# A change to a kernel

A Trainium2 kernel in raw Bass for eight cores. Each change is traced through the code before it is run; then its result is given, and at the end why.

## The inputs

From the reference program:

~~~python
D_MODEL = 1024
BATCH = 16
SEQ = 2048
DEPTH = 2
DEC_BATCH = 128
DEC_SEQ = 8
HEAD_DIM = 64
N_HEADS = D_MODEL // 128
KV_HEADS = N_HEADS // 4
Q_W = N_HEADS * HEAD_DIM
KV_W = KV_HEADS * HEAD_DIM
WINDOW = 128
CHUNK = 128
GM_GROUPS = 4
GM_W = D_MODEL // 2
GM_GW = GM_W // GM_GROUPS
SC_W = D_MODEL // 2
CONV_W = 3
D_FF = 2816
N_BRANCH = 3
IN_COLS = Q_W + 2 * KV_W + 2 * GM_W + 3 * SC_W
ALPHA = (2.0 * DEPTH) ** 0.25
BETA = (8.0 * DEPTH) ** -0.25
LN_EPS = 1e-5
def setup_inputs(seed: int = 0) -> dict:
    key = jax.random.key(seed)
    ks = iter(jax.random.split(key, 32))
    def nrm(shape, scale):
        return jax.random.normal(next(ks), shape, jnp.float32) * scale
    L, D = DEPTH, D_MODEL
    return {
        "x_prompt": nrm((BATCH, SEQ, D), 1.0),
        "x_sample": nrm((DEC_BATCH, DEC_SEQ, D), 1.0),
        "cache_k_win": nrm((L, DEC_BATCH, WINDOW, KV_HEADS, HEAD_DIM), 1.0),
        "cache_v_win": nrm((L, DEC_BATCH, WINDOW, KV_HEADS, HEAD_DIM), 1.0),
        "state_mixconv": nrm((L, DEC_BATCH, CONV_W - 1, SC_W), 1.0),
        "state_ffnconv": nrm((L, DEC_BATCH, CONV_W - 1, 2 * D_FF), 1.0),
        "w_in": nrm((L, D, IN_COLS), D ** -0.5),
        "w_gate": nrm((L, D, N_BRANCH * D), D ** -0.5),
        "b_gate": nrm((L, N_BRANCH * D), 0.1),
        "gmlp_ln_g": 1.0 + nrm((L, GM_W), 0.1),
        "gmlp_ln_b": nrm((L, GM_W), 0.1),
        "gmlp_ws": nrm((L, GM_GROUPS, CHUNK, CHUNK), CHUNK ** -0.5),
        "gmlp_bs": 1.0 + nrm((L, GM_GROUPS, CHUNK), 0.1),
        "mixconv_w": nrm((L, CONV_W, SC_W), CONV_W ** -0.5),
        "attn_sinks": nrm((L, N_HEADS), 0.5),
        "p_attn": nrm((L, Q_W, D), BETA * Q_W ** -0.5),
        "p_gmlp": nrm((L, GM_W, D), BETA * GM_W ** -0.5),
        "p_conv": nrm((L, SC_W, D), BETA * SC_W ** -0.5),
        "w_o": nrm((L, D, D), BETA * D ** -0.5),
        "ln1_g": 1.0 + nrm((L, D), 0.1),
        "ln1_b": nrm((L, D), 0.1),
        "w_up": nrm((L, D, 2 * D_FF), D ** -0.5),
        "ffn_conv_w": nrm((L, CONV_W, 2 * D_FF), CONV_W ** -0.5),
        "ffn_conv_b": nrm((L, 2 * D_FF), 0.02),
        "w_down": nrm((L, D_FF, D), BETA * D_FF ** -0.5),
        "ln2_g": 1.0 + nrm((L, D), 0.1),
        "ln2_b": nrm((L, D), 0.1),
    }
~~~

## The kernel

This version passes the check below. Parts that the changes do not touch are left out, as marked.

~~~python
import numpy as np
from contextlib import ExitStack
import concourse.bass as bass
import concourse.mybir as mybir
from concourse.bass_utils import run_bass_kernel_spmd
F32 = mybir.dt.float32
BF16 = mybir.dt.bfloat16
AF = mybir.ActivationFunctionType
ALU = mybir.AluOpType
D = 1024
DFF = 2816
NUP = 44
L = 2
# ... lines 14 to 18 left out
UP_PIECES = [[(0, 2), (2, 2), (4, 2), (6, 2), (8, 2), (10, 1)],
             [(11, 2), (13, 2), (15, 2), (17, 2), (19, 2), (21, 1)]]
# ... lines 21 to 28 left out
    def inc(self, *event):
        self.n += self.step
        assert not self.final or self.table[event] == self.n, event
        self.table[event] = self.n
        return self.sem, self.step
    def after(self, *event):
        if self.final:
            return self.sem, self.table[event]
        return self.sem, self.step
# ... lines 38 to 45 left out
    def wait_ge(self, sem, value):
        if self.seen.get(sem.name, 0) < value:
            self.e.wait_ge(sem, value)
            self.seen[sem.name] = value
class Group:
    def __init__(self, gi, b, g, ngrp):
        self.gi, self.b, self.g = gi, b, g
        self.fold = gi == 0
        self.nt = 9 if self.fold else 8
        self.halves = [(0, 512), (512, 512)] + ([(1024, 128)] if self.fold else [])
        self.nh = len(self.halves)
        self.first = g == 0
        self.last = g == ngrp - 1
        assert not (self.fold and self.last)
        self.state_tile = 8 if self.fold else 7 if self.last else None
        self.state_out = self.state_tile is not None
    def half_of(self, t):
        return t // 4
def mixer_steps(nt):
# ... lines 65 to 83 left out
    while proj or att:
        two = nt == 9 and proj and proj[0][0] == 'gu'
        if proj:
            out.append(proj.pop(0))
# ... lines 88 to 103 stand in the diff
    hs = range(3 if nt == 9 else 2)
    late = [(j, which, h) for h in hs[1:] for j in range(4) for which in 'ag'] if hf == 0 else []
    out = late + [(j, which, h) for j in range(11 if hf else 4, hf * 11 + 10) for which in 'ag' for h in hs]
# ... lines 107 to 118 stand in the diff
    return [early(i) for i in range(8)] + up_rest(nt, hf)
class Prog:
    def __init__(self, nseq, seqlen, table, final):
        self.nseq, self.seqlen = nseq, seqlen
        self.ngrp = seqlen // 1024
# ... lines 124 to 126 left out
        self.groups = []
# ... lines 128 to 130 left out
    def declare(self):
# ... lines 132 to 162 left out
        self.scr = nc.dram_tensor("wscr", [L, N_PIECE, 128, SLOT_EL], BF16, kind="Internal").ap()
# ... lines 164 to 170 left out
        self.mcp = dout("mcp", [L, ns, 2, 512])
        self.fcp = dout("fcp", [L, ns, 2, 2 * DFF])
        self.kws = dout("kws", [L, 16, 128, 128])
        self.vws = dout("vws", [L, 16, 128, 128])
        self.mcs = dout("mcs", [L, 32, 512])
        self.fcs = dout("fcs", [L, 32, 2 * DFF])
        self.gvs = dout("gvs", [L, 128, 512])
    def alloc(self, es):
# ... lines 179 to 182 left out
        self.xT = sb("xT", [128, 8, 1152], BF16)
# ... lines 184 to 199 left out
        self.identf = sb("identf", [128, 128], F32)
        self.identb = sb("identb", [128, 128], BF16)
# ... lines 202 to 210 left out
        self.stg0 = sb("stg0", [128, 256], F32)
        self.stg1 = sb("stg1", [128, 512], F32)
        self.vaugc = sb("vaugc", [128, 16, 2, 65], BF16)
        self.pb = es.enter_context(nc.psum_tensor("pb", [128, 8, 512], F32))
        low = self.macc[:, 0:2, :].rearrange("p a b -> p (a b)").bitcast(BF16)
        high = self.macc[:, 2:4, :].rearrange("p a b -> p (a b)")
        self.kcT = low.rearrange("p (q s) -> p q s", q=16)
# ... lines 218 to 223 stand in the diff
        self.pe_done = count("pe_done")
        self.act_done = count("act_done")
        self.dve_done = count("dve_done")
# ... lines 227 to 229 left out
        self.wd_in = count("wd_in", 16)
        self.wd_saved = [count("wd_saved%d" % i, 16) for i in range(2)]
        self.const_in = count("const_in", 16)
# ... lines 233 to 239 stand in the diff
        self.gln_in = count("gln_in", 16)
        self.ln_in = count("ln_in", 16)
        self.k_cache_in = count("k_cache_in", 16)
# ... lines 243 to 249 left out
        self.st_out = [count("st_out%d" % i, 16) for i in range(2)]
    def make_pieces(self):
        self.pieces = []
        for grp in self.groups:
            for l in range(L):
                first = len(self.pieces)
                def add(parts, pe_event):
                    nel = max(off + k * n for (off, (k, n), _) in parts)
                    self.pieces.append(dict(parts=parts, l=l, pidx=len(self.pieces) - first, nel=nel,
                                            fresh=grp.gi == 0, pe_event=pe_event))
# ... lines 260 to 262 left out
                add(win(C_Q, 512), ('q', gi, l, 3, grp.nh - 1))
                add(win(C_K, 256), ('v', gi, l, grp.nt - 1))
# ... lines 265 to 271 stand in the diff
                    for i in range(3):
                        c0 = i * 1024 + dp * 256
# ... lines 274 to 276 left out
                for ch in range(2):
                    add([(0, (8, 512), self.w_o[l, :, ch * 512:(ch + 1) * 512].rearrange("(k p) c -> p k c", p=128))],
                        ('wo', gi, l, grp.nt - 1))
# ... lines 280 to 286 stand in the diff
                assert len(self.pieces) - first == N_PIECE
# ... lines 288 to 299 left out
    def x_bf16(self, n, t):
        i = (t % (4 if n else 5)) * 2
        return self.tb[:, i:i + 2, :].rearrange("p a b -> p (a b)")
    def sc_tile(self, c, h):
        return self.ffs[:, 4 + c % 2, :] if h == 2 else self.tf[:, 2 + (c % 2) * 2 + h, :]
# ... lines 305 to 311 stand in the diff
        return self.act_done.after(what, *ev)
# ... lines 313 to 317 left out
    def tensor(self, e):
        w = Waits(e)
        pe, act, dve, pool = self.pe_done, self.act_done, self.dve_done, self.pool_done
        xT, ar, pb = self.xT, self.ar, self.pb
        freed = [None] * 8
        used = [0]
        def take(reader, *tile, banks=1):
            used[0] += used[0] % banks
            b = used[0] % 8
            used[0] += banks
            for i in range(b, b + banks):
                if freed[i] is not None:
                    w.wait_ge(*freed[i])
                freed[i] = reader
            self.bank_of[tile] = b
            return pb[:, b, :] if banks == 1 else pb[:, b:b + 2, :].rearrange("p a b -> p (a b)")
        w.wait_ge(*pool.after('identf'))
        def params():
            for l in range(L):
# ... lines 337 to 341 left out
                e.transpose(p[:, 208:212], st[0:4, 256:384], self.identf[0:4, 0:4]).then_inc(*pe.inc('prm', l))
        def gmlp_prep(grp, l):
# ... lines 344 to 349 left out
            if grp.fold:
                w.wait_ge(*dve.after('gws_wide', gi, l))
                p = take(dve.after('wst_s', gi, l), 'wst_s', gi, l)
                for g in range(4):
# ... lines 354 to 360 stand in the diff
            for kc in range(8):
                r = e.matmul(p[:, 0:cols], lhsT=wv[:, kc, c0:c0 + 128], rhs=xT[:, kc, h0:h0 + cols],
# ... lines 363 to 380 left out
        def gmlp_block(grp, l, t):
# ... lines 382 to 385 left out
            u, c0 = 12 + t // 2, (t % 2) * 512
# ... lines 387 to 391 left out
        def cache_prep(grp, l):
            gi = grp.gi
            for q8 in range(2):
# ... lines 395 to 398 left out
                r.then_inc(*pe.inc('kcT', gi, l, q8))
# ... lines 400 to 404 left out
        def mixer(grp, l):
# ... lines 406 to 415 stand in the diff
                elif what == 'k':
# ... lines 417 to 430 left out
            for what, i in mixer_steps(nt):
# ... lines 432 to 447 left out
                elif what == 'sc':
                    w.wait_ge(*self.w_in_slot[n_sc % NSLOT].after(n_sc))
                    feature_major(grp, n_sc, self.wview(n_sc, 0, 8, 512), i * 128, 8, from_x, ('sc', gi, l, i),
                                  [act.after('sc', gi, l, i, h) for h in range(nh)])
                elif what == 'sh':
# ... lines 453 to 459 stand in the diff
                    token_major(ph, 512, grp.state_tile, self.wview(n_sh, 0, 8, 512)).then_inc(*pe.inc('mc', gi, l))
# ... lines 461 to 519 left out
        def sample_cached(grp, l):
# ... lines 521 to 524 left out
            for q in range(16):
                for gI in range(2):
                    col = ((q % 8) * 2 + gI) * 32
# ... lines 528 to 543 left out
        def sample_up(grp, l, j, which, k, wv):
            gi = grp.gi
            j0, nj = (UP_PIECES[0] + UP_PIECES[1])[k]
# ... lines 547 to 557 left out
        def merge(grp, l):
            gi, nt, nh = grp.gi, grp.nt, grp.nh
# ... lines 560 to 577 left out
        def wo(grp, l):
            gi, nt = grp.gi, grp.nt
            n = self.piece(gi, l, 19)
            w.wait_ge(*dve.after('merged', gi, l, 6, grp.nh - 1))
# ... lines 582 to 584 left out
            for t in range(nt):
                p = take(dve.after('x1', gi, l, t), 'wo', gi, l, t, banks=2)
                order = [(ch, kc) for ch in range(2) for kc in range(8)]
# ... lines 588 to 612 stand in the diff
                        token_major(p, nj * 128, grp.state_tile, wv).then_inc(*pe.inc('us', gi, l, j0, part))
            def down(p, hf, t, js):
                for ch in range(2):
                    for jl in js:
                        r = e.matmul(p[:, ch * 512:(ch + 1) * 512], lhsT=ar[:, 11 + jl, t * 128:(t + 1) * 128],
                                     rhs=ar[:, jl, ch * 512:(ch + 1) * 512], start=(jl == 0), stop=(jl == 10))
# ... lines 619 to 626 stand in the diff
                for t in range(nt):
                    p = take(dve.after('x2', gi, l, hf, t), 'dn', gi, l, hf, t, banks=2)
                    if t == 0:
                        w.wait_ge(*pool.after('h', gi, l, hf * 11 + 8, 0))
                        down(p, hf, t, range(9))
# ... lines 632 to 637 stand in the diff
                merge(grp, l)
                wo(grp, l)
                nxt = self.after_layer(grp, l)
# ... lines 641 to 649 left out
    def scalar(self, e):
# ... lines 651 to 653 left out
        def ps(*tile):
            return self.pb[:, self.bank_of.get(tile, 0), :]
# ... lines 656 to 664 left out
        def scale_x(grp, n, t):
            gi = grp.gi
            w.wait_ge(*dve.after('ln', gi, n, t, 'rstd'))
            if self.cast_on_vector(grp, n, t):
                w.wait_ge(*dve.after('xb', gi, n, t))
            e.activation(self.x_tok[:, t, :], self.x_tok[:, t, :], AF.Identity, bias=0.0, scale=self.lnst[:, t % 4, 15:16]).then_inc(
                *act.inc('ln', gi, n, t, 'scaled'))
        def cast_x(grp, n, t):
# ... lines 673 to 680 stand in the diff
            elif what == 's':
# ... lines 682 to 687 stand in the diff
                e.copy(ar[:, unit, h0:h0 + cols], ps(*ev, h)[:, 0:cols]).then_inc(*act.inc(*ev, h))
# ... lines 689 to 692 left out
        def mixer(grp, l):
            gi, nt = grp.gi, grp.nt
# ... lines 695 to 701 stand in the diff
                    w.wait_ge(*pe.after('q', gi, l, c, h))
                    e.copy(ar[:, c, h0:h0 + cols], ps('q', gi, l, c, h)[:, 0:cols]).then_inc(*act.inc('q', gi, l, c, h))
                elif what == 'k':
# ... lines 705 to 710 left out
                    e.copy(self.kT[:, 128 + h0:128 + h0 + cols], ps('k', gi, l, i)[:, 0:cols]).then_inc(*act.inc('k', gi, l, i))
# ... lines 712 to 721 left out
            for what, i in mixer_steps(nt):
                if what == 'gu':
                    evict(grp, 4 + i, 'gu', gi, l, i)
                elif what == 'gv':
                    root('gv', gi, l, i)
                    if i == 8:
                        w.wait_ge(*dve.after('gvn', gi, l, i))
                        e.copy(ar[:, 16, 0:512], self.ffs[:, 0:4, :].rearrange("p a b -> p (a b)")).then_inc(*act.inc('gvn', gi, l, i))
                elif what == 'sb':
                    evict(grp, 8 + i, 'sb', gi, l, i)
                elif what == 'sc':
                    w.wait_ge(*pe.after('sc', gi, l, i))
                    for h, (h0, cols) in enumerate(grp.halves):
# ... lines 735 to 741 stand in the diff
                elif what == 'score':
# ... lines 743 to 761 left out
                elif what == 's1':
                    w.wait_ge(*pe.after('pv0', gi, l))
                    for hq in range(2):
                        for gI in range(2):
                            src = ps('pv0', gi, l, hq)[0:65, 0:512].rearrange("p (q g h t) -> p q g h t", q=8, g=2, h=4)
# ... lines 767 to 797 left out
        def ffn(grp, l):
            gi, nt, nh = grp.gi, grp.nt, grp.nh
# ... lines 800 to 811 left out
            nxt = self.after_layer(grp, l)
            n_up = [0]
            def up(j, which, h):
                n_up[0] += 1
                h0, cols = grp.halves[h]
                col = j if which == 'a' else 22 + j
                w0, w1, w2 = (self.p_fcw(l, k, col) for k in range(3))
                w.wait_ge(*pe.after('up', gi, l, j, which, h))
                p = ps('up', gi, l, j, which, h)
                if j >= 3:
                    w.wait_ge(*pool.after('h', gi, l, j - 3, h))
                elif j == 2 and nxt:
                    w.wait_ge(*pe.after('wst_s' if nxt[0].fold else 'wst', nxt[0].gi, nxt[1]))
                e.activation(self.ff_slot(j, which, h)[:, 0:cols], p[:, 0:cols], AF.Identity,
                             bias=self.p_fcb(l, col), scale=w2).then_inc(*act.inc('tap2', gi, l, j, which, h))
                if h < 2 and not (grp.last and h == 1):
                    if h == 1 and not grp.first:
                        w.wait_ge(*pool.after('edge1', gi, l, j, which, 0))
                    elif h == 0 and not grp.first:
                        w.wait_ge(*pool.after('edge1', gi - 1, l, j, which, 1))
                    edge = self.upc[:, l, col, (grp.g * 2 + h) % 2, :]
# ... lines 833 to 844 stand in the diff
                        w.wait_ge(*self.stage_before['us' + part, gi, l, j0])
                        e.copy(stg[:, 0:nj * 128], ps('us', gi, l, j0, part)[:, 0:nj * 128]).then_inc(
                            *act.inc('us', gi, l, j0, part))
            for hf in range(2):
                if hf == 0:
                    for what, i in steps(UP_ACT9 if grp.fold else UP_ACT):
                        if what == 'i':
                            up(*early(i))
                        else:
                            norm_step(grp, 2 * l + 1, what, i)
                for item in up_rest(nt, hf):
# ... lines 856 to 867 stand in the diff
                merge(grp, l)
                for what, i in steps(WO_ACT9 if grp.fold else WO_ACT):
                    norm_step(grp, 2 * l + 1, what, i)
                ffn(grp, l)
    def vector(self, e):
# ... lines 873 to 875 left out
        def ps(*tile):
            return self.pb[:, self.bank_of.get(tile, 0), :]
# ... lines 878 to 881 left out
        e.tensor_copy(self.identb[:], self.identf[:]).then_inc(*dve.inc('identb'))
# ... lines 883 to 918 left out
        def ln_rows(grp, n, t):
# ... lines 920 to 926 left out
            e.scalar_tensor_tensor(x, x, st[:, 12:13], self.lnbc[:, 0, :], ALU.subtract, ALU.mult).then_inc(*dve.inc('ln', gi, n, t, 'g'))
            inverse('ln', gi, n, t)
# ... lines 929 to 935 stand in the diff
            gi = grp.gi
# ... lines 937 to 974 left out
        def mixer(grp, l):
            gi, nt, nh = grp.gi, grp.nt, grp.nh
# ... lines 977 to 989 left out
            for what, i in mixer_steps(nt):
# ... lines 991 to 1015 left out
                elif what == 'sh':
                    w.wait_ge(*pe.after('sh', gi, l, i))
                    for h, (h0, cols) in enumerate(grp.halves):
                        src = ps('sh', gi, l, i, h)[:, 0:cols]
                        scv = self.sc_tile(i, h)[:, 0:cols]
                        if h < 2:
                            dst = uT[:, i, 2 + h0:2 + h0 + cols]
                        else:
                            dst = self.uTs[:, i, :].rearrange("p (s j) -> p s j", j=10)[:, :, 2:10]
# ... lines 1025 to 1037 stand in the diff
                            w.wait_ge(*self.stage_before['stage1', gi, l])
                        e.tensor_tensor(self.stg1[:, :], ps('mc_h', gi, l)[:, 0:512], tf[:, 2, :], ALU.mult).then_inc(*dve.inc('mc', gi, l))
# ... lines 1040 to 1115 left out
        def wo(grp, l, nxt):
            gi, nt = grp.gi, grp.nt
            w.wait_ge(*dve.so_far())
            for t in range(nt):
# ... lines 1120 to 1125 left out
                e.scalar_tensor_tensor(x, x, ALPHA, ps2('wo', gi, l, t), ALU.mult, ALU.add).then_inc(*dve.inc('x1', gi, l, t))
# ... lines 1127 to 1130 left out
        def taps(grp, l, j, which, h):
            gi = grp.gi
            cols = grp.halves[h][1]
            col = j if which == 'a' else 22 + j
            w0, w1 = self.p_fcw(l, 0, col), self.p_fcw(l, 1, col)
            w.wait_ge(*pe.after('up', gi, l, j, which, h))
            ev = (gi, l, j, which, h)
            p = ps('up', *ev)[:, 0:cols]
# ... lines 1139 to 1146 stand in the diff
            else:
                c0 = c0.rearrange("p (s j) -> p s j", j=8)
                p = p.rearrange("p (s j) -> p s j", j=8)
                cy = ps('up', *ev)[:, 128:160].rearrange("p (s r) -> p s r", r=2)
                e.scalar_tensor_tensor(c0[:, :, 1:8], p[:, :, 0:7], w1, c0[:, :, 1:8], ALU.mult, ALU.add).then_inc(*dve.inc('tap1', *ev))
                w.wait_ge(*dve.after('tap1', *ev))
                e.scalar_tensor_tensor(c0[:, :, 2:8], p[:, :, 0:6], w0, c0[:, :, 2:8], ALU.mult, ALU.add).then_inc(*dve.inc('tap0', *ev))
                w.wait_ge(*dve.after('tap0', *ev))
                e.scalar_tensor_tensor(c0[:, :, 0:1], cy[:, :, 1:2], w1, c0[:, :, 0:1], ALU.mult, ALU.add).then_inc(*dve.inc('past1', *ev))
                w.wait_ge(*dve.after('past1', *ev))
                e.scalar_tensor_tensor(c0[:, :, 0:2], cy[:, :, 0:2], w0, c0[:, :, 0:2], ALU.mult, ALU.add).then_inc(*dve.inc('past0', *ev))
# ... lines 1158 to 1174 left out
        for grp in self.groups:
            for l in range(L):
                mixer(grp, l)
                merge(grp, l)
                nxt = self.after_layer(grp, l)
# ... lines 1180 to 1183 left out
    def pool(self, e):
# ... lines 1185 to 1191 left out
        def load(n):
# ... lines 1193 to 1206 left out
            else:
                src = self.scr[pc['l'], pc['pidx'], :, 0:pc['nel']]
# ... lines 1209 to 1228 left out
        def load_xb(gi, t):
            if gi >= len(self.groups) or t >= self.groups[gi].nt:
# ... lines 1231 to 1240 stand in the diff
        def ln_out(grp, n, t):
# ... lines 1242 to 1270 left out
        for grp in self.groups:
            gi, nh = grp.gi, grp.nh
            for l in range(L):
# ... lines 1274 to 1297 left out
                def product(j, which, h):
# ... lines 1299 to 1301 left out
                    col = j if which == 'a' else 22 + j
                    ev = (gi, l, j, which, h)
                    if h < 2 and not (grp.first and h == 0):
                        c0 = self.ff_slot(j, which, h)
                        edge = self.upc[:, l, col, 1 - (grp.g * 2 + h) % 2, :]
# ... lines 1307 to 1333 left out
    def sync(self, e):
# ... lines 1335 to 1358 left out
        def save_wd(grp, l, hf):
            if grp.gi:
                return
            w.wait_ge(*self.wd_in.after(0, l, hf))
# ... lines 1363 to 1378 stand in the diff
                pg, pl = (gi, l - 1) if l else (gi - 1, L - 1)
                w.wait_ge(*dve.after('merged', pg, pl, 7, self.groups[pg].nh - 1))
# ... lines 1381 to 1396 left out
        def mixer(grp, l):
# ... lines 1398 to 1404 left out
            if grp.state_out:
                w.wait_ge(*act.after('kv_stage', gi, l))
                if not grp.fold:
                    e.dma_start(out=self.kwp[l, grp.b], in_=self.stg0[:, 0:128]).then_inc(*self.kv_out.inc(gi, l, 0))
                    e.dma_start(out=self.vwp[l, grp.b], in_=self.stg0[:, 128:256]).then_inc(*self.kv_out.inc(gi, l, 1))
                else:
                    e.dma_start(out=self.kws[l][:, 120:128, :], in_=self.stg0[:, 0:128]).then_inc(*self.kv_out.inc(gi, l, 0))
                    e.dma_start(out=self.vws[l][:, 120:128, :], in_=self.stg0[:, 128:256]).then_inc(*self.kv_out.inc(gi, l, 1))
# ... lines 1413 to 1416 left out
            if grp.fold:
                w.wait_ge(*dve.after('gvn', gi, l, 8))
# ... lines 1419 to 1432 stand in the diff
            if k >= 12:
                return
            j0, nj = (UP_PIECES[0] + UP_PIECES[1])[k]
            b = k % 3
            if k >= 3:
                j1, nj1 = (UP_PIECES[0] + UP_PIECES[1])[k - 3]
                w.wait_ge(*pe.after('up', 0, l, j1 + nj1 - 1, 'g', 2))
            else:
                w.wait_ge(*dve.after('merged', 0, l, 7, 2))
            for i, which in enumerate('ag'):
                c0 = self.us_column(l, which, j0)
                e.dma_start(out=self.sfst[b * 32:b * 32 + 32, i * nj * 128:(i + 1) * nj * 128],
                            in_=self.sffn[l][:, c0:c0 + nj * 128]).then_inc(*self.sffn_in[b].inc(0, l, k, which))
        def ffn(grp, l):
            gi, nt = grp.gi, grp.nt
# ... lines 1448 to 1479 stand in the diff
                        dst = self.y_p[grp.b, r0:r0 + 128, :] if t < 8 else self.y_s
                        e.dma_start(out=dst, in_=self.x_tok[:, t, :]).then_inc(*self.y_out[t].inc(gi))
                        if nxt and t < 8:
                            w.wait_ge(*self.y_out[t].after(gi))
# ... lines 1484 to 1499 stand in the diff
            gi = grp.gi
            for l in range(L):
                mixer(grp, l)
                if l == 0 and gi == 0:
                    for t in range(9):
                        src = self.xp[0, t * 128:(t + 1) * 128, :] if t < 8 else self.xs
                        e.dma_start(out=self.x_tok[:, t, :], in_=src).then_inc(*self.x_in[t].inc('x', 0))
# ... lines 1507 to 1509 left out
                    save(n + i + NSLOT)
# ... lines 1511 to 1518 stand in the diff
                if grp.fold:
# ... lines 1520 to 1525 left out
    def stage_order(self):
        self.stage_before = {}
        last0 = last1 = None
        for grp in self.groups:
# ... lines 1530 to 1549 stand in the diff
        with ExitStack() as es:
# ... lines 1551 to 1648 left out
~~~

## The check

Each version is built for the chip and then run in the instruction-level simulator with its race detector on. The run must end, and the outputs must be finite and agree with the reference within bounds. A version can fail by a data race, a semaphore race, a deadlock, NaN or inf, wrong values, a read of memory that it has not written, or a refusal by the build. The simulator fills memory that was never written with NaN and refuses most reads of bytes that still belong to an earlier tile. The race detector takes semaphore waits and drains, with what follows from them, as order. Queue order serves between TensorE's matmuls and transposes, except in the row-tile case below; on another engine it does not order a compute instruction's write after an earlier compute instruction's read, whatever the distance. It also counts as data races, when nothing orders them, two engines on one PSUM bank and 32-partition quadrant, reads included; two matmuls from different row tiles of one tiling mode into one bank and quadrant; and two Pool instructions in which different Q7 cores both read or both write the same 16 partitions, the cores being counted from each operand's start partition. A wait on an engine's compute instruction covers its earlier compute instructions. Most reads of SBUF or PSUM bytes last written under another tensor's name are refused, padding included.

## Change 1, to the kernel above

~~~diff
--- before.py
+++ after.py
@@ -88,16 +88,21 @@
         for _ in range(min(len(att), 2 if two else 1)):
             out.append(att.pop(0))
     return out
-WO_ACT = 'r0 s0 r1 s1 c0 r2 s2 c1 r3 s3 c2 r4 c3 s4 r5 s5 c4 r6 s6'
-UP_ACT = 'i0 r7 c5 i1 c6 i2 s7 i3 i4 i5 i6 i7'
-DN_ACT = 'r0 s0 r1 s1 c0 r2 s2 c1 r3 s3 c2 r4 c3 s4 r5 s5 c4 r6 s6'
-QKV_PE = 'q0 q1 q2 q3 k0 v0 v1 v2 v3'
-QKV_ACT = 'q0 c5 r7 q1 c6 q2 s7 q3 k0'
-END_ACT = 'r0 s0 r1 s1 r2 s2 r3 s3 r4 s4 r5 s5 r6 s6 r7 s7'
-WO_ACT9 = WO_ACT + ' c5 r7 s7 c6 r8'
-UP_ACT9 = 'i0 c7 i1 s8 i2 i3 i4 i5 i6 i7'
-DN_ACT9 = DN_ACT + ' c5 r7 s7 c6 r8'
-QKV_ACT9 = 'q0 q1 c7 q2 s8 q3 k0'
+WO_ACT = 'r0 s0 r1 s1 c0 r2 s2 c1 e0 r3 s3 c2 e1 r4 c3 s4 e2 r5 e3 s5'
+UP_PE = 'i0 i1 T4 i2 T5 i3 i4 T6 i5 T7 i6 i7'
+UP_ACT = 'i0 c4 r6 e4 s6 r7 c5 i1 e5 i2 c6 e6 s7 i3 e7 i4 i5 i6 i7'
+DN_ACT = 'r0 s0 r1 s1 c0 r2 s2 e0 c1 r3 s3 e1 c2 r4 s4 e2 c3 r5 s5 e3 c4 r6 s6'
+QKV_PE = 'q0 q1 T5 q2 q3 T6 k0 T7 v0 v1 v2 v3'
+QKV_ACT = 'e4 q0 c5 r7 q1 e5 q2 c6 s7 q3 e6 k0 e7'
+END_ACT = 'r0 s0 e0 r1 s1 e1 r2 s2 e2 r3 s3 e3 r4 s4 e4 r5 s5 e5 r6 s6 e6 e7 r7 s7'
+WO_ACT9 = WO_ACT + ' c4 r6 s6 e4'
+UP_PE9 = 'i0 i1 T5 i2 T6 i3 i4 T7 i5 T8 i6 i7'
+UP_ACT9 = 'i0 c5 r7 e5 s7 r8 c6 i1 e6 i2 c7 e7 s8 i3 e8 i4 i5 i6 i7'
+DN_ACT9 = DN_ACT + ' e4 c5 r7 s7'
+QKV_PE9 = 'q0 q1 T6 q2 q3 T7 k0 T8 v0 v1 v2 v3'
+QKV_ACT9 = 'e5 q0 c6 r8 q1 e6 q2 c7 s8 q3 e7 k0 e8'
+END_ACT9 = END_ACT + ' r8 s8'
+FIRST = 'T0 T1 T2 T3 q0 q1 q2 q3 k0 v0 v1 v2 v3 T4 T5 T6 T7 q4 q5 q6 q7 k1 v4 v5 v6 v7 T8 q8 q9 q10 q11 k2 v8'
 def steps(text):
     return [(x[0], int(x[1:])) for x in text.split()]
 def up_rest(nt, hf):
@@ -107,12 +112,14 @@
     return out + [(hf * 11 + 10, which, h) for h in hs for which in 'ag']
 def early(i):
     return i // 2, 'ag'[i % 2], 0
-def qkv_order(nt, act, fresh):
-    first = QKV_PE
-    if act and not fresh:
-        first = QKV_ACT9 if nt == 9 else QKV_ACT
+def qkv_order(grp, l, act):
+    if grp.gi == 0 and l == 0:
+        return steps(FIRST.replace('T', 'e') if act else FIRST)
+    first = (QKV_ACT9 if act else QKV_PE9) if grp.nt == 9 else QKV_ACT if act else QKV_PE
+    if l == 0:
+        first = 'q0 q1 q2 q3 k0 v0 v1 v2 v3'
     out = steps(first) + steps('q4 q5 q6 q7 k1 v4 v5 v6 v7')
-    return out + (steps('q8 q9 q10 q11 k2 v8') if nt == 9 else [])
+    return out + (steps('q8 q9 q10 q11 k2 v8') if grp.nt == 9 else [])
 def up_order(nt, hf):
     if hf:
         return up_rest(nt, hf)
@@ -218,6 +225,7 @@
         self.ckst = high.bitcast(BF16).rearrange("p (q c) -> p q c", q=16)
         self.o0T = high[0:65, :]
         self.o0w = self.o0T.rearrange("p (g h q t) -> p g h q t", g=2, h=4, q=16)
+        self.stc = self.stg1[:, 0:96]
         self.sfst = self.tb[:, 8:10, :].rearrange("p a b -> p (a b)").bitcast(F32)
         def count(name, step=1):
             return Count(nc, es, name, self.table, self.final, step)
@@ -233,7 +241,6 @@
         self.prm_in = [count("prm_in%d" % i, 16) for i in range(L)]
         self.x_in = [count("x_in%d" % t, 16) for t in range(9)]
         self.xb_in = [count("xb_in%d" % i, 16) for i in range(5)]
-        self.xT_in = [count("xT_in%d" % t, 16) for t in range(9)]
         self.y_out = [count("y_out%d" % t, 16) for t in range(9)]
         self.gws_in = count("gws_in", 16)
         self.gbs_in = count("gbs_in", 16)
@@ -265,7 +272,7 @@
                 add(win(C_GU, 512), ('gu', gi, l, 3))
                 add(win(C_GV, 512), ('gv', gi, l, grp.nt - 1))
                 add(win(C_SB, 512), ('sb', gi, l, 3))
-                end = ('mc', gi, l) if grp.state_out else ('sh', gi, l, 3)
+                end = ('mc', gi, l) if grp.fold else ('sh', gi, l, 3)
                 add(win(C_SC, 512), end)
                 add(win(C_SH, 512), end)
                 for dp in range(4):
@@ -280,7 +287,7 @@
                 for hf in range(2):
                     for (j0, nj) in UP_PIECES[hf]:
                         n = nj * 128
-                        end = ('us', gi, l, j0, 'g') if grp.state_out else ('up', gi, l, j0 + nj - 1, 'g', grp.nh - 1)
+                        end = ('us', gi, l, j0, 'g') if grp.fold else ('up', gi, l, j0 + nj - 1, 'g', grp.nh - 1)
                         add([(0, (8, n), self.w_up[l, :, j0 * 128:j0 * 128 + n].rearrange("(k p) c -> p k c", p=128)),
                              (8 * n, (8, n), self.w_up[l, :, DFF + j0 * 128:DFF + j0 * 128 + n].rearrange("(k p) c -> p k c", p=128))],
                             end)
@@ -305,7 +312,7 @@
     def us_column(self, l, which, j0):
         return (j0 if which == 'a' else 22 + j0) * 128
     def cast_on_vector(self, grp, n, t):
-        return t == grp.nt - 1 and n < 2 * L
+        return t == grp.nt - 1 and 0 < n < 2 * L
     def end_of_use(self, what, *ev):
         if what == 'up':
             return self.dve_done.after('past0' if ev[-1] == 2 else 'tap0', *ev)
@@ -354,7 +361,19 @@
                     r = e.transpose(p[:, g * 128:(g + 1) * 128], self.macc[:, 2, g * 128:(g + 1) * 128], self.identf[:])
                 r.then_inc(*pe.inc('wst_s', gi, l))
         def build_xT(grp, n, t):
-            w.wait_ge(*self.xT_in[t].after(grp.gi, n))
+            gi = grp.gi
+            if self.cast_on_vector(grp, n, t):
+                w.wait_ge(*dve.after('xb', gi, n, t))
+            elif n:
+                w.wait_ge(*act.after('xb', gi, n, t))
+            else:
+                w.wait_ge(*dve.after('identb'))
+                w.wait_ge(*self.xb_in[t % 5].after(gi, t))
+            p = take(act.after('xT', gi, n, t), 'xT', gi, n, t)[:].bitcast(BF16)
+            xb = self.x_bf16(n, t)
+            for kc in range(8):
+                r = e.transpose(p[:, kc * 128:(kc + 1) * 128], xb[:, kc * 128:(kc + 1) * 128], self.identb[:])
+            r.then_inc(*pe.inc('xT', gi, n, t))
         def half_major(grp, h, wv, c0, *ev):
             h0, cols = grp.halves[h]
             p = take(self.end_of_use(*ev, h), *ev, h)
@@ -406,10 +425,12 @@
             gi, nt, nh = grp.gi, grp.nt, grp.nh
             n = self.piece(gi, l, 0)
             wq, wkv = self.wview(n, 0, 8, 512), self.wview(n + 1, 0, 8, 256)
-            for what, i in qkv_order(nt, False, l == 0):
+            for what, i in qkv_order(grp, l, False):
+                if what == 'T':
+                    build_xT(grp, 2 * l, i)
+                    continue
                 half = i if what == 'k' else i // 4
-                for t in range(4 * half, min(4 * half + 4, nt)):
-                    build_xT(grp, 2 * l, t)
+                w.wait_ge(*act.after('xT', gi, 2 * l, min(4 * half + 3, nt - 1)))
                 if what == 'q':
                     w.wait_ge(*self.w_in_slot[n % NSLOT].after(n))
                     half_major(grp, half, wq, (i % 4) * 128, 'q', gi, l, i % 4)
@@ -453,7 +474,7 @@
                     w.wait_ge(*self.w_in_slot[n_sh % NSLOT].after(n_sh))
                     feature_major(grp, n_sh, self.wview(n_sh, 0, 8, 512), i * 128, 8, from_x, ('sh', gi, l, i),
                                   [dve.after('u', gi, l, i, h) for h in range(nh)])
-                elif what == 'mc' and grp.state_out:
+                elif what == 'mc' and grp.fold:
                     pc = take(act.after('mc_c', gi, l), 'mc_c', gi, l)
                     ph = take(dve.after('mc', gi, l), 'mc_h', gi, l)
                     token_major(pc, 512, grp.state_tile, self.wview(n_sc, 0, 8, 512))
@@ -588,25 +609,28 @@
                 if t == 0:
                     order = [(ch, kc) for ch in range(2) for kc in range(7)] + [(0, 7), (1, 7)]
                 for ch, kc in order:
+                    if t == nt - 1 and (ch, kc) == (1, 0):
+                        build_xT(grp, 2 * l + 1, nt - 5)
                     if kc == 7:
                         w.wait_ge(*dve.after('merged', gi, l, 7, grp.nh - 1))
                     r = e.matmul(p[:, ch * 512:(ch + 1) * 512], lhsT=ar[:, 16 + kc, t * 128:(t + 1) * 128],
                                  rhs=wv[ch][:, kc, 0:512], start=(kc == 0), stop=(kc == 7))
                 r.then_inc(*pe.inc('wo', gi, l, t))
+                if 4 <= t < nt - 1:
+                    build_xT(grp, 2 * l + 1, t - 4)
         def ffn(grp, l):
             gi, nt, nh = grp.gi, grp.nt, grp.nh
             n = self.piece(gi, l, 21)
             def up(j, which, h):
                 k, (j0, nj) = next((k, pc) for k, pc in enumerate(UP_PIECES[0] + UP_PIECES[1]) if pc[0] <= j < pc[0] + pc[1])
                 w.wait_ge(*self.w_in_slot[(n + k) % NSLOT].after(n + k))
-                for t in range(4 * h, min(4 * h + 4, nt)):
-                    build_xT(grp, 2 * l + 1, t)
+                w.wait_ge(*act.after('xT', gi, 2 * l + 1, min(4 * h + 3, nt - 1)))
                 wv = self.wview(n + k, 0 if which == 'a' else 8 * nj * 128, 8, nj * 128)
                 if h == 2:
                     sample_up(grp, l, j, which, k, wv)
                 else:
                     half_major(grp, h, wv, (j - j0) * 128, 'up', gi, l, j, which)
-                if grp.state_out and (j, which, h) == (j0 + nj - 1, 'g', nh - 1):
+                if grp.fold and (j, which, h) == (j0 + nj - 1, 'g', nh - 1):
                     for part in 'ag':
                         p = take(act.after('us', gi, l, j0, part), 'us', gi, l, j0, part)
                         wv = self.wview(n + k, 0 if part == 'a' else 8 * nj * 128, 8, nj * 128)
@@ -619,8 +643,11 @@
                 return r
             for hf in range(2):
                 if hf == 0:
-                    for i in range(8):
-                        up(*early(i))
+                    for what, i in steps(UP_PE9 if grp.fold else UP_PE):
+                        if what == 'T':
+                            build_xT(grp, 2 * l + 1, i)
+                        else:
+                            up(*early(i))
                 for item in up_rest(nt, hf):
                     up(*item)
                 w.wait_ge(*self.wd_in.after(gi, l, hf))
@@ -632,6 +659,14 @@
                     w.wait_ge(*pool.after('h', gi, l, hf * 11 + 10, min(t // 4, nh - 1)))
                     r = down(p, hf, t, range(9, 11) if t == 0 else range(11))
                     r.then_inc(*pe.inc('dn', gi, l, hf, t))
+                    if hf == 1 and l < L - 1 and t >= 3:
+                        build_xT(grp, 2 * l + 2, t - 3)
+                    if hf == 1 and l == L - 1 and t < 8 and gi + 1 < len(self.groups):
+                        build_xT(self.groups[gi + 1], 0, t)
+                    if grp.last and (hf, t) == (1, 0):
+                        w.wait_ge(*act.after('state', gi, l, 21, 'g', 1))
+                        p = take(act.after('states', gi, l), 'states', gi, l)
+                        e.transpose(p[0:96, 0:128], self.stc[:], self.identf[:]).then_inc(*pe.inc('states', gi, l))
         for grp in self.groups:
             for l in range(L):
                 mixer(grp, l)
@@ -673,8 +708,13 @@
             gi = grp.gi
             w.wait_ge(*pool.after('ln', gi, n, t, 'out'))
             if t >= 4:
-                w.wait_ge(*self.xT_in[t - 4].after(gi, n))
+                w.wait_ge(*pe.after('xT', gi, n, t - 4))
             e.copy(self.x_bf16(n, t), self.x_tok[:, t, :]).then_inc(*act.inc('xb', gi, n, t))
+        def take_xT(grp, n, t):
+            gi = grp.gi
+            w.wait_ge(*pe.after('xT', gi, n, t))
+            e.copy(self.xT[:, :, t * 128:(t + 1) * 128],
+                   ps('xT', gi, n, t)[:].bitcast(BF16).rearrange("p (k t) -> p k t", k=8)).then_inc(*act.inc('xT', gi, n, t))
         def norm_step(grp, n, what, t):
             if what == 'r':
                 root('ln', grp.gi, n, t)
@@ -682,6 +722,8 @@
                 scale_x(grp, n, t)
             elif what == 'c':
                 cast_x(grp, n, t)
+            else:
+                take_xT(grp, n, t)
         def evict(grp, unit, *ev):
             w.wait_ge(*pe.after(*ev))
             for h, (h0, cols) in enumerate(grp.halves):
@@ -695,7 +737,7 @@
             if gi == 0 and l > 0:
                 for i in range(2):
                     w.wait_ge(*self.wd_saved[i].after(l - 1, 1))
-            for what, i in qkv_order(nt, True, l == 0):
+            for what, i in qkv_order(grp, l, True):
                 if what == 'q':
                     c, h = i % 4, i // 4
                     h0, cols = grp.halves[h]
@@ -735,7 +777,7 @@
                         if i >= 2:
                             w.wait_ge(*dve.after('u', gi, l, i - 2, h))
                         e.copy(self.sc_tile(i, h), ps('sc', gi, l, i, h)[:, 0:cols]).then_inc(*act.inc('sc', gi, l, i, h))
-                elif what == 'mc' and grp.state_out:
+                elif what == 'mc' and grp.fold:
                     w.wait_ge(*pe.after('mc', gi, l))
                     w.wait_ge(*dve.after('u', gi, l, 2, 0))
                     e.copy(tf[:, 2, :], ps('mc_c', gi, l)[:, 0:512]).then_inc(*act.inc('mc_c', gi, l))
@@ -833,12 +875,21 @@
                     e.activation(edge[:, 0:2], p[:, cols - 2:cols], AF.Identity, bias=0.0, scale=w0)
                     e.activation(edge[:, 2:3], p[:, cols - 1:cols], AF.Identity, bias=0.0, scale=w1).then_inc(
                         *act.inc('edge', gi, l, j, which, h))
+                elif h == 1:
+                    if l > 0:
+                        w.wait_ge(*pe.after('states', gi, l - 1))
+                    elif gi > 1:
+                        w.wait_ge(*pe.after('states', gi - self.ngrp, L - 1))
+                    else:
+                        w.wait_ge(*self.st_out[1].after('us', 0, L - 1, UP_PIECES[1][-1][0], 1))
+                    e.copy(self.stc[:, 0:88].rearrange("p (r c) -> p r c", r=2)[:, :, col], p[:, cols - 2:cols]).then_inc(
+                        *act.inc('state', gi, l, j, which, h))
                 if which == 'g':
                     pend.append((j, h, n_up[0]))
                 while pend and pend[0][2] <= n_up[0] - 2:
                     finish()
                 j0, nj = next(pc for pc in UP_PIECES[0] + UP_PIECES[1] if pc[0] <= j < pc[0] + pc[1])
-                if grp.state_out and (j, which, h) == (j0 + nj - 1, 'g', grp.nh - 1):
+                if grp.fold and (j, which, h) == (j0 + nj - 1, 'g', grp.nh - 1):
                     for part in 'ag':
                         stg = self.stg0 if part == 'a' else self.stg1
                         w.wait_ge(*pe.after('us', gi, l, j0, part))
@@ -856,12 +907,19 @@
                     up(*item)
                 while pend:
                     finish()
+                if hf == 1 and grp.last:
+                    w.wait_ge(*pe.after('states', gi, l))
+                    w.wait_ge(*self.stage_before['states', gi, l])
+                    e.copy(self.stg0[0:96, 0:128], ps('states', gi, l)[0:96, 0:128]).then_inc(*act.inc('states', gi, l))
                 if hf == 1 and l < L - 1:
                     for what, i in steps(DN_ACT9 if grp.fold else DN_ACT):
                         norm_step(grp, 2 * l + 2, what, i)
                 elif hf == 1:
-                    for what, i in steps(END_ACT + (' r8 s8' if grp.fold else '')):
-                        norm_step(grp, 2 * L, what, i)
+                    for what, i in steps(END_ACT9 if grp.fold else END_ACT):
+                        if what != 'e':
+                            norm_step(grp, 2 * L, what, i)
+                        elif gi + 1 < len(self.groups):
+                            take_xT(self.groups[gi + 1], 0, i)
         for grp in self.groups:
             for l in range(L):
                 mixer(grp, l)
@@ -929,7 +987,7 @@
             if self.cast_on_vector(grp, n, t):
                 w.wait_ge(*dve.after('ln', gi, n, t, 'rstd'))
                 if t >= 4:
-                    w.wait_ge(*self.xT_in[t - 4].after(gi, n))
+                    w.wait_ge(*pe.after('xT', gi, n, t - 4))
                 e.scalar_tensor_tensor(self.x_bf16(n, t), x, st[:, 15:16], self.lnbc[:, 1, :], ALU.mult, ALU.add).then_inc(
                     *dve.inc('xb', gi, n, t))
         def gmlp_block(grp, l, t):
@@ -1025,13 +1083,22 @@
                             src = src.rearrange("p (s j) -> p s j", j=8)
                             scv = scv.rearrange("p (s j) -> p s j", j=8)
                         w.wait_ge(*act.after('sc', gi, l, i, h))
+                        if grp.last and h == 1:
+                            if l > 0:
+                                w.wait_ge(*pe.after('states', gi, l - 1))
+                            elif gi > 1:
+                                w.wait_ge(*pe.after('states', gi - self.ngrp, L - 1))
+                            else:
+                                w.wait_ge(*self.st_out[1].after('us', 0, L - 1, UP_PIECES[1][-1][0], 1))
+                            e.tensor_tensor(self.stc[:, 88:96].rearrange("p (r c) -> p r c", r=2)[:, :, i], src[:, cols - 2:cols],
+                                            scv[:, cols - 2:cols], ALU.mult).then_inc(*dve.inc('mc_col', gi, l, i))
                         e.tensor_tensor(dst, src, scv, ALU.mult).then_inc(*dve.inc('u', gi, l, i, h))
                     conv_chunk(grp, l, i)
                 elif what == 'mc':
                     if not grp.last:
                         w.wait_ge(*dve.after('u', gi, l, 3, 1))
                         e.tensor_copy(self.ucar[:, l, :, :], uT[:, :, 1024:1026]).then_inc(*dve.inc('u_carry_out', gi, l))
-                    if grp.state_out:
+                    if grp.fold:
                         w.wait_ge(*act.after('mc_c', gi, l))
                         w.wait_ge(*pe.after('mc', gi, l))
                         if ('stage1', gi, l) in self.stage_before:
@@ -1139,8 +1206,7 @@
             c0 = self.ff_slot(j, which, h)[:, 0:cols]
             w.wait_ge(*act.after('tap2', *ev))
             if h < 2:
-                if not (grp.last and h == 1):
-                    w.wait_ge(*act.after('edge', *ev))
+                w.wait_ge(*act.after('state' if grp.last and h == 1 else 'edge', *ev))
                 e.scalar_tensor_tensor(c0[:, 1:cols], p[:, 0:cols - 1], w1, c0[:, 1:cols], ALU.mult, ALU.add).then_inc(*dve.inc('tap1', *ev))
                 w.wait_ge(*dve.after('tap1', *ev))
                 e.scalar_tensor_tensor(c0[:, 2:cols], p[:, 0:cols - 2], w0, c0[:, 2:cols], ALU.mult, ALU.add).then_inc(*dve.inc('tap0', *ev))
@@ -1231,10 +1297,9 @@
                 return
             grp = self.groups[gi]
             if t >= 5:
-                w.wait_ge(*self.xT_in[t - 5].after(gi, 0))
+                w.wait_ge(*pe.after('xT', gi, 0, t - 5))
             elif gi > 0:
-                for t2 in range(self.groups[gi - 1].nt):
-                    w.wait_ge(*self.xT_in[t2].after(gi - 1, 2 * L - 1))
+                w.wait_ge(*pe.after('xT', gi - 1, 2 * L - 1, self.groups[gi - 1].nt - 1))
             r0 = grp.g * 1024 + t * 128
             src = self.xp[grp.b, r0:r0 + 128, :] if t < 8 else self.xs
             e.dma_start(out=self.x_bf16(0, t), in_=src).then_inc(*self.xb_in[t % 5].inc(gi, t))
@@ -1363,16 +1428,6 @@
             for i, (u0, u1) in enumerate(((0, 6), (6, 11))):
                 e.dma_start(out=self.scr_wd[l, hf, :, u0 * 1024:u1 * 1024].rearrange("p (u c) -> p u c", c=1024),
                             in_=self.ar[:, u0:u1, 0:1024]).then_inc(*self.wd_saved[i].inc(l, hf))
-        def transpose_x(grp, n, t):
-            gi = grp.gi
-            if self.cast_on_vector(grp, n, t) and n:
-                w.wait_ge(*dve.after('xb', gi, n, t))
-            elif n:
-                w.wait_ge(*act.after('xb', gi, n, t))
-            else:
-                w.wait_ge(*self.xb_in[t % 5].after(gi, t))
-            e.dma_start_transpose(out=self.xT[:, :, t * 128:(t + 1) * 128], in_=self.x_bf16(n, t)).then_inc(
-                *self.xT_in[t].inc(gi, n))
         def gmlp_prep(grp, l):
             gi = grp.gi
             if gi or l:
@@ -1419,14 +1474,11 @@
                 e.dma_start(out=self.gvs[l], in_=self.ffs[:, 0:4, :].rearrange("p a b -> p (a b)")).then_inc(*self.gvs_out.inc(l))
             save(n + 3 + NSLOT)
             save(n + 4 + NSLOT)
-            if grp.state_out:
+            if grp.fold:
                 w.wait_ge(*dve.after('mc', gi, l))
-                if not grp.fold:
-                    e.dma_start(out=self.mcp[l, grp.b], in_=self.stg1[126:128, :]).then_inc(*self.st_out[1].inc('mc', gi, l, 0))
-                else:
-                    for r in range(2):
-                        e.dma_start(out=self.mcs[l].rearrange("(s r) c -> s r c", r=2)[:, r, :],
-                                    in_=self.stg1[6 + r:128:8, :]).then_inc(*self.st_out[1].inc('mc', gi, l, r))
+                for r in range(2):
+                    e.dma_start(out=self.mcs[l].rearrange("(s r) c -> s r c", r=2)[:, r, :],
+                                in_=self.stg1[6 + r:128:8, :]).then_inc(*self.st_out[1].inc('mc', gi, l, r))
             save(n + 5 + NSLOT)
             save(n + 6 + NSLOT)
         def load_past(l, k):
@@ -1448,32 +1500,27 @@
             n = self.piece(gi, l, 21)
             for hf in range(2):
                 for (j0, nj) in UP_PIECES[hf]:
-                    if grp.state_out:
+                    if grp.fold:
                         for i, which in enumerate('ag'):
                             stg = self.stg0 if which == 'a' else self.stg1
                             cc = self.us_column(l, which, j0)
                             cols = nj * 128
                             w.wait_ge(*act.after('us', gi, l, j0, which))
-                            if not grp.fold:
-                                e.dma_start(out=self.fcp[l, grp.b][:, cc:cc + cols], in_=stg[126:128, 0:cols]).then_inc(
-                                    *self.st_out[i].inc('us', gi, l, j0, 0))
-                            else:
-                                for r in range(2):
-                                    e.dma_start(out=self.fcs[l].rearrange("(s r) c -> s r c", r=2)[:, r, cc:cc + cols],
-                                                in_=stg[6 + r:128:8, 0:cols]).then_inc(*self.st_out[i].inc('us', gi, l, j0, r))
+                            for r in range(2):
+                                e.dma_start(out=self.fcs[l].rearrange("(s r) c -> s r c", r=2)[:, r, cc:cc + cols],
+                                            in_=stg[6 + r:128:8, 0:cols]).then_inc(*self.st_out[i].inc('us', gi, l, j0, r))
                     save(n + NSLOT)
                     n += 1
                     if grp.fold:
                         load_past(l, n - self.piece(gi, l, 21) + 2)
-                if hf == 1 and l < L - 1:
-                    for t in range(nt):
-                        transpose_x(grp, 2 * l + 2, t)
+                if hf == 1 and grp.last:
+                    w.wait_ge(*act.after('states', gi, l))
+                    e.dma_start(out=self.fcp[l, grp.b].rearrange("r (c p) -> (r c) p", p=128), in_=self.stg0[0:88, 0:128]).then_inc(
+                        *self.st_out[0].inc('states', gi, l, 0))
+                    e.dma_start(out=self.mcp[l, grp.b].rearrange("r (c p) -> (r c) p", p=128), in_=self.stg0[88:96, 0:128]).then_inc(
+                        *self.st_out[0].inc('states', gi, l, 1))
                 if hf == 1 and l == L - 1:
                     nxt = self.groups[gi + 1] if gi + 1 < len(self.groups) else None
-                    if nxt:
-                        w.wait_ge(*pe.after('up', gi, l, 21, 'g', grp.nh - 1))
-                        for t in range(min(nxt.nt, 5)):
-                            transpose_x(nxt, 0, t)
                     for t in range(nt):
                         w.wait_ge(*pool.after('ln', gi, 4, t, 'out'))
                         r0 = grp.g * 1024 + t * 128
@@ -1484,16 +1531,12 @@
                             r0 = nxt.g * 1024 + t * 128
                             e.dma_start(out=self.x_tok[:, t, :], in_=self.xp[nxt.b, r0:r0 + 128, :]).then_inc(
                                 *self.x_in[t].inc('x', nxt.gi))
-                        if nxt and t + 5 < nxt.nt:
-                            transpose_x(nxt, 0, t + 5)
                 if hf == 0:
                     save_wd(grp, l, 1)
-        for t in range(4):
-            transpose_x(self.groups[0], 0, t)
+        for i in range(2):
+            w.wait_ge(*self.xb_in[2 + i].after(0, 2 + i))
         constants()
         gmlp_prep(self.groups[0], 0)
-        for t in range(4, 9):
-            transpose_x(self.groups[0], 0, t)
         for n in range(NSLOT):
             save(n)
         for grp in self.groups:
@@ -1511,8 +1554,6 @@
                 nxt = self.after_layer(grp, l)
                 if nxt:
                     gmlp_prep(*nxt)
-                for t in range(grp.nt):
-                    transpose_x(grp, 2 * l + 1, t)
                 save_wd(grp, l, 0)
                 for i in range(12, 14):
                     save(n + i + NSLOT)
@@ -1530,20 +1571,22 @@
             if not grp.state_out:
                 continue
             gi = grp.gi
-            nr = 2 if grp.fold else 1
             for l in range(L):
                 if last0:
                     self.stage_before['stage0', gi, l] = last0
                 last0 = self.kv_out.after(gi, l, 1)
-                if last1:
-                    self.stage_before['stage1', gi, l] = last1
-                last1 = self.st_out[1].after('mc', gi, l, nr - 1)
-                for hf in range(2):
-                    for (j0, nj) in UP_PIECES[hf]:
+                if grp.fold:
+                    if last1:
+                        self.stage_before['stage1', gi, l] = last1
+                    last1 = self.st_out[1].after('mc', gi, l, 1)
+                    for (j0, nj) in UP_PIECES[0] + UP_PIECES[1]:
                         self.stage_before['usa', gi, l, j0] = last0
                         self.stage_before['usg', gi, l, j0] = last1
-                        last0 = self.st_out[0].after('us', gi, l, j0, nr - 1)
-                        last1 = self.st_out[1].after('us', gi, l, j0, nr - 1)
+                        last0 = self.st_out[0].after('us', gi, l, j0, 1)
+                        last1 = self.st_out[1].after('us', gi, l, j0, 1)
+                else:
+                    self.stage_before['states', gi, l] = last0
+                    last0 = self.st_out[0].after('states', gi, l, 1)
     def build(self):
         nc = self.nc
         self.declare()
~~~

### Trace

**1. The diff in order.**
- Step strings: `e` (ACT takes a transposed tile) and `T` (PE transposes one) join them. `qkv_order` now takes the group and layer.
- `stc = stg1[:, 0:96]` is added; the semaphores `xT_in` go.
- Piece ends, `us`, `mc`, and the waits on stg1 become fold-only.
- `cast_on_vector` excludes n = 0.
- `build_xT` becomes eight PE transposes into one PSUM bank; `take_xT` copies them to `xT`. Calls stand in q/k/v, `wo`, `up` and `down`.
- PE transposes `stc` as `states`; ACT copies it to stg0; sync writes fcp and mcp.
- ACT writes `state` columns, DVE writes `mc_col`; `taps` waits on `state`.
- Pool's `load_xb` and the x casts wait on PE's `xT`. Sync loses all DMA transposes and gains two `xb_in` waits.
- `stage_order` is rewritten.

**2. Is the transpose legal and right-sized?** The bank is 512 fp32, bitcast to 1024 bf16; eight blocks of 128 fill 2048 bytes, one bank. Input, identity and output are all bf16. The Trainium skill's PSUM page says that a transpose writes the input dtype and that 2-byte elements land at their own addresses with unit step, even runs and word-aligned starts; each run is 128 elements. ACT reads bf16 from PSUM, which that page allows. `identb` is waited for in the n = 0 branch, which runs first. Legal.

**3. Is `xT` overwritten while PE still reads it?** `take_xT` waits `pe.after('xT', gi, n, t)`. For n = 1, T0 is issued in `wo`, after all q/k/v, gu, sc and gate matmuls. For n = 2, T sits in `down`, hf 1, and then in q/k/v, and for the next group's n = 0 in `down`, hf 1, all after every up matmul. In UP, e4 writes columns 512 to 639 while i0 reads 0 to 511. Matmuls finish in program order, so the wait covers the readers.
In the other direction, PE waits act xT at `min(4 * half + 3, nt - 1)`: 3, 7, 8. ACT takes tiles in ascending order, so the one wait covers the others.

**4. Are all tiles built and taken once?** nt = 8, `wo`: t = 4..6 give T0..2, t = 7 gives T3 before (1,0); UP_PE gives T4..7. WO_ACT takes e0..e3, UP_ACT e4..e7. nt = 9: T0..3 at t = 4..7, T4 at t = 8, then T5..8; ACT9 takes e0..e4, then e5..e8. `down` of layer 0: t ≥ 3 gives T0..4 (or 0..5), then T5..7 (or T6..8); DN_ACT and QKV_ACT take 0..3 and 4..7, the 9 forms 0..4 and 5..8. Last layer: T0..7 and e0..e7. The counts match, and so do the c, r and s counts, with the last cast on DVE.

**5. Do PE and ACT wait on each other?** WO, nt = 8: T3 at t = 7 needs c3; before it ACT has e1 (T1, at t = 5) and r4 (t = 4). T2 needs c2, after e0 and s3. With nt = 9, T4 at t = 8 needs c4, after e3 (T3, at t = 7).
UP: T5 needs c5, preceded by i0, e4, s6, r7; T4 comes just after i1 on PE. T6 needs c6, after e5 and i2, both earlier on PE. T7 needs the DVE cast, which waits for T3 and, through rstd, for ACT's r7, issued after e4 (T4, earlier on PE).
Banks (nt = 8, with a next layer): after the last `wo` pair at b, T3 takes b+2, wst b+3, i0 b+4, i1 b+5, T4 b+6, i2 b+7, T5 b, i3 b+1, i4 b+2 (needs e3), T6 b+3 (needs DVE's wst), i5 b+4 (taps of i0), T7 b+5 (taps of i1). ACT has issued all that these need before e6 and e7.
QKV: T5 needs c5 after e4, q0; T6 needs c6 after q1, e5, q2. In `down`, T(k) reuses the bank of T(k-2), whose e precedes the c needed. No cycle in printed lines.

**6. Does a bf16 slot get reused early?** `cast_x` and the DVE cast wait pe xT of t-4. For t < 4, ACT has already taken all of the previous n, hence PE has read it. Pool's loads wait for T of t-5, or for the previous group's last n = 3 transpose. That last wait covers four slots; slot 4 is also `sfst`, whose protection before the gi = 1 load lies in Pool lines left out. The old guard was likewise only on the n = 3 transposes, and `load_past` waits merged, after PE's T4 and T8.

**7. Is `stc` fully written?** ACT reaches `elif h == 1` only in last groups: 44 columns times two rows, index r*44 + col. DVE writes 88 + r*4 + i for i = 0..3. So 96 columns are written on 128 partitions. PE waits `state` for (21, 'g', 1), the last up item in `up_rest`, which covers earlier ACT writes; the DVE writes precede `merged` 7, already awaited by PE. Closed.

**8. Who still reads `stc` when it is rewritten?** gi = 1, l = 0 waits the last `us` DMA of group 0 layer 1 on `st_out[1]`; l = 1 waits PE `states` of l = 0; gi = 3 waits `states` of gi - 2 = 1, l = 1. Both writers carry these waits.

**9. Do DVE and ACT meet in one PSUM bank?** ACT's `state` copy reads the up bank after tap2. For h < 2, `taps` now waits `state` for the last group's h = 1 and `edge` otherwise, before its first PSUM read. `mc_col` precedes `u` on DVE, and `u` releases the bank.

**10. stg0 and the outputs.** `states` waits `kv_out` of that layer; the next kv staging waits `st_out[0]` for both DMAs, a full total. fcp viewed as (r c) p has row r*44 + c, and `g` starts at 22*128 = 2816 = DFF. mcp rows are r*4 + c. The last two token columns are tokens 1022 and 1023, raw up and the product, as before.

**11. The new sync waits.** `xb_in[2]` and `[3]` must reach 16; their second increments (t = 7, 8) come only after PE consumed t = 2, 3, so 16 can only mean the first loads.

**12. What the left-out lines hold.** ACT lines 712-721 must pass `e` to `norm_step` and skip `v`; Pool must load next-group tiles 5 to 7 before the late layer norms, and make `identf` before load 5. None of this is printed, and no printed line contradicts it.

**13. Weighing.** No printed line gives a fault. The riskiest new access is PE's read of `stc`, closed by `w.wait_ge(*act.after('state', gi, l, 21, 'g', 1))` together with the earlier `merged` wait. The residual risk is a deadlock through Pool's unseen order. The forecast is a pass.

Verdict before the run: it passes the check (chance of passing: 75 in 100).

### Result

The version passed the check. It also gave the right result on a Trainium2 chip.

## Why change 1 passed

A near version failed with a data race:

~~~text
RaceCondition: Single-core race (core 0)
WRITE(stg1) without proper synchronization with prior op READ(stg1) that updates st_out1 to 816, but this WRITE only waited on st_out1 >= 800. The prior op is SDMA packets on HWDGE queue of SP (qSPDynamicHW) engines 0,1,2,3,4,5,6,7,8,9,10,11,12,13,14,15 (#308 on engine 0).
Prior Instruction I-49594 :  SP DMACopy out=[dt.float32@fcs_set+185728:[[11264, 16], [1, 128]]] in=[dt.float32@stg1_set+3072:[[4096, 16], [1, 128]]] queue=qSPDynamicHW mode=Copy oob_is_err=True cce_op=AluOpType.bypass single_packet=False ant_dge_precooked=False  update:S[st_out1]+=16
[cut]
~~~

From that version to this one:

~~~diff
--- before.py
+++ after.py
@@ -881,4 +881,6 @@
                     elif gi > 1:
                         w.wait_ge(*pe.after('states', gi - self.ngrp, L - 1))
+                    else:
+                        w.wait_ge(*self.st_out[1].after('us', 0, L - 1, UP_PIECES[1][-1][0], 1))
                     e.copy(self.stc[:, 0:88].rearrange("p (r c) -> p r c", r=2)[:, :, col], p[:, cols - 2:cols]).then_inc(
                         *act.inc('state', gi, l, j, which, h))
@@ -1087,4 +1089,6 @@
                             elif gi > 1:
                                 w.wait_ge(*pe.after('states', gi - self.ngrp, L - 1))
+                            else:
+                                w.wait_ge(*self.st_out[1].after('us', 0, L - 1, UP_PIECES[1][-1][0], 1))
                             e.tensor_tensor(self.stc[:, 88:96].rearrange("p (r c) -> p r c", r=2)[:, :, i], src[:, cols - 2:cols],
                                             scv[:, cols - 2:cols], ALU.mult).then_inc(*dve.inc('mc_col', gi, l, i))
~~~

The place most easily broken is `self.stc = self.stg1[:, 0:96]`. It shares bytes with the fold group's staging tile, which sync stores by DMA, for instance `in_=stg[6 + r:128:8, 0:cols]` into fcs. In group 1, layer 0, ACT's `state` copies and DVE's `mc_col` products are the first writes to `stc`. No earlier `states` transpose exists to wait for, so both take the `else` arm: `self.st_out[1].after('us', 0, L - 1, UP_PIECES[1][-1][0], 1)`. That event is the last store from stg1, row r = 1 of the last piece of group 0's last layer.

The near version lacked both `else` arms. Its message names a write to stg1 after a read by an SP DMA into fcs that brings `st_out1` to 816, while the write had only waited for 800, one DMA of 16 short. The store at 816 is the r = 0 store of that last piece, since its source starts at 3072 = 6 × 512. The count of 800 is reached by the r = 1 store of the piece before, for which ACT waits when it stages the last piece. Group 0 makes 26 stores from stg1 in each of its two layers, so the `else` arms wait for 2 × 26 × 16 = 832. The message does not name the writing instruction; `mc_col` is likely, since it comes first in the layer.

The rule comes from the message and the DMA page: a DMA may still be reading its source until its full completion count arrives, so an engine's rewrite must be ordered after that read, here by a wait for that count. Later rewrites wait on PE's `states`, the only reader of `stc` from then on.

The trace in hindsight. The forecast was right. Step 8 decided it: it names the wait on the last `us` DMA for gi = 1, l = 0 and says both writers carry it. Recounted: 88 + 8 = 96 columns, 8 × 128 × 2 = 2048 bytes, and tiles T0 to T7 or T0 to T8 each built and taken once; these hold. Step 12 rested on left-out ACT and Pool lines, and step 6 on Pool's unseen guard of slot 4; the pass settles both doubts for the simulator, and the correct chip run agrees.

To carry over. When a new buffer is laid over a staging tile that DMAs read, check that its first writers, on every engine, are ordered after every DMA out of that tile, here by a wait for the full count on `st_out[1]`, including the first trip, where no earlier reader of the new buffer exists.
